# A change to a kernel

A Trainium2 kernel in Tile. Each change is traced through the code before it is run; then its result is given, and at the end why.

## The inputs

From the reference program:

~~~python
D_MODEL = 1024
BATCH = 1
SEQ = 256
DEPTH = 1
GLA_HEADS = 4
GLA_DK = 32
GLA_DV = 64
GLA_GATE_RANK = 16
GLA_TAU = 16.0
GLA_CHUNK = 64
DIFF_HEADS = 4
DIFF_D = 64
DIFF_QBLOCK = 128
RET_HEADS = 4
RET_DK = 64
RET_DV = 64
RET_CHUNK = 128
T5_BUCKETS = 32
T5_MAX_DIST = 128
N_EXPERTS = 32
TOP_K = 4
D_FF = D_MODEL
SWIGLU_LIMIT = 7.0
SWIGLU_ALPHA = 1.702
MOE_BLOCK = 256
PLE_DIM = 256
DEEPNORM_ALPHA = (2 * DEPTH) ** 0.25
DEEPNORM_BETA = (8 * DEPTH) ** -0.25
LN_EPS = 1e-5
HEAD_NORM_EPS = 1e-5
MIX_WIDTH = GLA_HEADS * GLA_DV + DIFF_HEADS * 2 * DIFF_D + RET_HEADS * RET_DV
IN_SPLITS = (GLA_HEADS * GLA_DK, GLA_HEADS * GLA_DK, GLA_HEADS * GLA_DV, GLA_GATE_RANK, GLA_HEADS * GLA_DV,
             DIFF_HEADS * 2 * DIFF_D, DIFF_HEADS * 2 * DIFF_D, DIFF_HEADS * 2 * DIFF_D,
             RET_HEADS * RET_DK, RET_HEADS * RET_DK, RET_HEADS * RET_DV, RET_HEADS * RET_DV)
IN_WIDTH = sum(IN_SPLITS)
kernel_name = "hymba_gla_diff_retnet_moe_deepnorm"
def setup_inputs(seed: int = 0) -> dict:
    key = jax.random.key(seed)
    ks = jax.random.split(key, 24)
    f32 = jnp.float32
    def nrm(k, shape, scale):
        return jax.random.normal(k, shape, f32) * scale
    return {
        "x": nrm(ks[0], (BATCH, SEQ, D_MODEL), 1.0),
        "p": nrm(ks[1], (DEPTH, BATCH, SEQ, PLE_DIM), 1.0),
        "w_in": nrm(ks[2], (DEPTH, D_MODEL, IN_WIDTH), D_MODEL ** -0.5),
        "w_gla_gate": nrm(ks[3], (DEPTH, GLA_GATE_RANK, GLA_HEADS * GLA_DK), GLA_GATE_RANK ** -0.5),
        "b_gla_gate": nrm(ks[4], (DEPTH, GLA_HEADS * GLA_DK), 0.1),
        "gla_norm_g": 1.0 + nrm(ks[5], (DEPTH, GLA_DV), 0.02),
        "diff_lambda": nrm(ks[6], (DEPTH, 4, DIFF_D), 0.1),
        "diff_norm_g": 1.0 + nrm(ks[7], (DEPTH, 2 * DIFF_D), 0.02),
        "w_out": nrm(ks[8], (DEPTH, MIX_WIDTH, D_MODEL), MIX_WIDTH ** -0.5 * DEEPNORM_BETA),
        "rel_bias": nrm(ks[9], (T5_BUCKETS, DIFF_HEADS), 0.5),
        "ln1_g": 1.0 + nrm(ks[10], (DEPTH, D_MODEL), 0.02),
        "ln1_b": nrm(ks[11], (DEPTH, D_MODEL), 0.02),
        "w_router": nrm(ks[12], (DEPTH, D_MODEL, N_EXPERTS), D_MODEL ** -0.5),
        "b_router": nrm(ks[13], (DEPTH, N_EXPERTS), 0.01),
        "w_gate_up": nrm(ks[14], (DEPTH, N_EXPERTS, D_MODEL, 2 * D_FF), D_MODEL ** -0.5),
        "b_gate_up": nrm(ks[15], (DEPTH, N_EXPERTS, 2 * D_FF), 0.01),
        "w_down": nrm(ks[16], (DEPTH, N_EXPERTS, D_FF, D_MODEL), D_FF ** -0.5 * DEEPNORM_BETA),
        "b_down": nrm(ks[17], (DEPTH, N_EXPERTS, D_MODEL), 0.01),
        "w_ple_gate": nrm(ks[18], (DEPTH, D_MODEL, D_MODEL), D_MODEL ** -0.5),
        "b_ple_gate": nrm(ks[19], (DEPTH, D_MODEL), 0.01),
        "w_ple_proj": nrm(ks[20], (DEPTH, PLE_DIM, D_MODEL), PLE_DIM ** -0.5 * DEEPNORM_BETA),
        "ln2_g": 1.0 + nrm(ks[21], (DEPTH, D_MODEL), 0.02),
        "ln2_b": nrm(ks[22], (DEPTH, D_MODEL), 0.02),
    }
def setup_inputs(seed=0):
    import zlib
    import numpy as np
    out = dict(_drawn_inputs(seed))
    spreads = {}
    factors = {'b_gla_gate': 3.85,
     'gla_norm_g': 6.635,
     'diff_norm_g': 3.616,
     'b_router': 3.117,
     'b_gate_up': 8.0,
     'b_down': 8.0,
     'b_ple_gate': 57.266,
     'ln2_g': 7.544,
     'ln2_b': 7.784}
    for name, (base, spread) in spreads.items():
        noise = np.random.default_rng([zlib.crc32(name.encode()), seed]).standard_normal(out[name].shape)
        drawn = base * np.exp(spread * noise) if base else spread * noise
        out[name] = __import__('jax').numpy.asarray(drawn.astype(out[name].dtype))
    for name, factor in factors.items():
        out[name] = (out[name] * factor).astype(out[name].dtype)
    return out
~~~

## The kernel

This version passes the check below. Parts that the changes do not touch are left out, as marked.

~~~python
import math
from contextlib import nullcontext, ExitStack
import numpy as np
import concourse.bass as bass
import concourse.tile as tile
from concourse import mybir
from concourse._compat import with_exitstack
F32 = mybir.dt.float32
F32R = mybir.dt.float32r
BF16 = mybir.dt.bfloat16
I32 = mybir.dt.int32
U32 = mybir.dt.uint32
# ... lines 13 to 16 left out
PSUM = bass.MemoryType.PSUM
P = 128
D = 1024
S = 256
NT = S // P
NK = D // P
NE = 32
NSLOT = 64
NOVER = 32
ALPHA = 2.0 ** 0.25
LAM_INIT = 0.2
EPS = 1e-5
NEG = -1.0e30
LEVELS = (256, 128, 64, 32, 16, 8, 4, 2)
RING = 22
# ... lines 32 to 38 stand in the diff
NRUN = NE
C_DEC = 0
C_COS = C_DEC + 1024
C_SIN = C_COS + 256
C_HSEL = C_SIN + 256
C_BIG = C_HSEL + 6
C_ID = 0
C_IOTA = C_ID + 128
C_TRI = C_IOTA + 64
# ... lines 48 to 65 left out
def shape_constants():
    c = np.zeros((P, C_BIG), np.float32)
    lm = np.zeros((P, 7 * 64), np.int32)
    i = np.arange(P)
    lg = np.log1p(-np.exp2(-5.0 - np.arange(4, dtype=np.float64)))
    rel = (np.arange(256)[None, :] - i[:, None]).astype(np.float64)
    dec = np.where(rel[:, None, :] >= 0, np.exp(np.maximum(rel, 0)[:, None, :] * lg[None, :, None]), 0.0) / 8.0
    c[:, C_DEC:C_DEC + 1024] = dec.reshape(P, 1024)
    pos = np.arange(S, dtype=np.float32)
    lin = np.linspace(0.0, 1.0, 32, dtype=np.float32)
    angle = np.repeat(np.float32(1.0) / (np.float32(10000.0) ** lin), 2).astype(np.float32)
    ph = (pos[:, None] * angle).astype(np.float32)
    sgn = np.where(np.arange(64) % 2 == 0, -1.0, 1.0)
    c[:, C_COS:C_COS + 256] = np.tile(np.cos(ph), (1, 2)).T
    c[:, C_SIN:C_SIN + 256] = np.tile(np.sin(ph) * sgn, (1, 2)).T
    for n, b in enumerate(LEVELS[1:]):
        h = b // 2
        t = np.array([q * b + h + r for q in range(P // b) for r in range(h)])
        same = (i[:, None] // b) == (t[None, :] // b)
        left = (i[:, None] % b) < h
        lm[:, n * 64:(n + 1) * 64] = same & left
    c[:, C_HSEL:C_HSEL + 4] = (i[:, None] // 32) == np.arange(4)[None, :]
    c[:, C_HSEL + 4:C_HSEL + 6] = (i[:, None] // 32) % 2 == np.arange(2)[None, :]
    s = np.zeros((P, C_SMALL), np.float32)
    s[:, C_ID:C_ID + 128] = np.eye(P)
    s[:, C_IOTA:C_IOTA + 64] = np.arange(1, 65)[None, :]
    s[:, C_TRI:C_TRI + 128] = i[:, None] < i[None, :]
    n = np.arange(256)
    nf = np.maximum(n, 1).astype(np.float32)
    large = 16 + (np.log(nf / np.float32(16)) / np.float32(math.log(8.0)) * np.float32(16)).astype(np.int32)
    buck = np.where(n < 16, n, np.minimum(large, 31))
    s[:32, C_BUCK:C_BUCK + 256] = (np.arange(32)[:, None] == buck[None, :])
    return c, s, lm
def lay_out(inp):
    a = {n: np.asarray(inp[n]) for n in _INS}
    r = np.zeros((P, R_ALL), np.float32)
    r[:, R_LN1G:R_LN1G + 8] = a["ln1_g"][0].reshape(8, P).T
    r[:, R_LN1B:R_LN1B + 8] = a["ln1_b"][0].reshape(8, P).T
    r[:, R_PLEB:R_PLEB + 8] = a["b_ple_gate"][0].reshape(8, P).T
# ... lines 105 to 109 left out
    glr = r[:, R_GLR:R_GLR + 256].reshape(P, 8, 32)
    glr[:, :, :16] = a["w_in"][0, :, 512:528].reshape(8, P, 16).transpose(1, 0, 2)
    r[:, R_GLR:R_GLR + 256] = glr.reshape(P, 256)
    for g in range(4):
        r[32 * g:32 * g + 16, R_GG:R_GG + 128] = a["w_gla_gate"][0]
    r[:, R_WR:R_WR + 256] = a["w_router"][0].reshape(8, P, NE).transpose(1, 0, 2).reshape(P, 256)
    r[0, R_RBROW:R_RBROW + NE] = a["b_router"][0]
    big, small, lmask = shape_constants()
    bgu = a["b_gate_up"][0].reshape(NE, 4, 2, P, 2).transpose(3, 4, 2, 1, 0)
    by_rows = lambda m, n: m.reshape(-1, n, P, m.shape[-1]).transpose(0, 2, 1, 3).reshape(-1, P, n * m.shape[-1])
    cols = lambda m, c, n: by_rows(m[:, c:c + n], m.shape[0] // P)[0]
    halves = lambda m, c: np.concatenate([cols(m, c, P), cols(m, c + P, P)], axis=1)
    w_in, w_last, w_pg, w_pp = a["w_in"][0], a["w_down"][0, NE - 1], a["w_ple_gate"][0], a["w_ple_proj"][0]
    return {
        "x": by_rows(a["x"][0], NT)[0], "xT": by_rows(np.ascontiguousarray(a["x"][0].T), NK)[0],
        "pT": by_rows(np.ascontiguousarray(a["p"][0, 0].T), 2)[0],
        "w_in": np.stack([(cols if c in (O_GO, *NATURAL) else halves)(w_in, c, *([256] if c in (O_GO, *NATURAL) else []))
                          for c in ZORDER]),
# ... lines 128 to 134 stand in the diff
        "ln2": np.concatenate([a["ln2_g"], a["ln2_b"]], axis=1), "big": big, "small": small, "lmask": lmask,
    }
@with_exitstack
def kernel_body(ctx, tc, x, xT_in, pT_in, w_in, w_out, diff_lambda, params, bgu_in, w_gate_up,
                      w_down, w_last, b_down, w_ple_gate, w_ple_proj, ln2, big, small, lmask_in, out, debug=None):
    nc = tc.nc
    dbg = debug or {}
    cp = ctx.enter_context(tc.tile_pool(name="cp", bufs=1))
    ring = ctx.enter_context(tc.tile_pool(name="ring", bufs=1))
# ... lines 144 to 154 left out
    loaded = {}
    def want(key, fn, dtype=F32):
        pending.append((key, fn, dtype))
    def aside(fn):
        pending.append((None, fn, None))
    def pump():
        while pending and (free or pending[0][0] is None):
            key, fn, dtype = pending.pop(0)
            if key is None:
                fn()
# ... lines 165 to 167 left out
            loaded[key] = fn(t)
    def done(key):
        loaded.pop(key)
        free.append(where.pop(key))
        pump()
    def temp(key, dtype=F32, pick=-1):
        t, s = slot_tile(dtype, pick)
        where[key] = s
        loaded[key] = t
        return t
    def retake(old, key, dtype=F32):
        loaded.pop(old)
        free.append(where.pop(old))
        return temp(key, dtype)
    def carve(t, *shapes):
        res, o = [], 0
        for sh in shapes:
            n = int(np.prod(sh))
            v = t[:, o:o + n]
            if len(sh) == 2:
                v = v.rearrange("p (a b) -> p a b", a=sh[0])
            o += n
            res.append(v)
        return res
    def load_cols(c, parts):
        def fn(u):
# ... lines 194 to 197 left out
        return fn
    def load_blocks(src, k):
        def fn(u):
            nc.sync.dma_start(u, src)
            return u.rearrange("p (k c) -> p k c", k=k)
        return fn
    def load_halves(src):
        def fn(u):
            for sl in (slice(0, 1024), slice(1024, 2048)):
                nc.sync.dma_start(u[:, sl], src[:, sl])
            return u.rearrange("p (h c w) -> p c h w", h=2, c=8)
        return fn
    def load_flat(src):
        def fn(u):
            nc.sync.dma_start(u, src)
            return u
        return fn
    def load_bd(u):
        nc.sync.dma_start(u[:NE, :D], b_down[0])
        return u[:NE, :D]
# ... lines 218 to 225 left out
    xT = temp("xT").rearrange("p (k t) -> p k t", k=NK)
    def load_first_cols(u):
        xu = xT.rearrange("p k t -> p (k t)")
        for q in range(4):
            sl = slice(512 * q, 512 * q + 512)
# ... lines 231 to 239 left out
    for i in WORDER:
        want(("wo", i), load_blocks(w_out[i], 2))
    want("xs", load_x)
    aside(lambda: load_third())
    room = {3: "act", 5: "swi", 12: "acc", 24: "out"}
    n_want = RING
    for e in range(NRUN + 1):
        units = []
        if e < NRUN:
            units += [(("gu", e, k), load_flat(w_gate_up[0, e, k * P:(k + 1) * P, :])) for k in range(NK)]
        if e >= 1:
            for i in range(4):
# ... lines 252 to 258 stand in the diff
        if e == BIAS_AT:
            units.insert(0, ("bd", load_bd))
        if e == LN2_AT:
            units.append(("ln2", load_ln2))
        if e in PLE_AT:
            i = PLE_AT.index(e)
            if i == 0:
                units += [("x1T", lambda u: u), ("plt", lambda u: load_pT(u))]
            units.append((("ple", i), load_blocks(w_ple_gate[i], NK)))
        for key, fn in units:
# ... lines 269 to 272 left out
            want(key, fn)
# ... lines 274 to 277 left out
    bgu = cp.tile([P, 2, 8, NE], F32, name="bgu")
    epsc = cp.tile([P, 1], F32, name="epsc")
    onec = cp.tile([P, 1], F32, name="onec")
    ident = ci[:, C_ID:C_ID + 128]
    iota = ci[:, C_IOTA:C_IOTA + 64]
    nc.vector.memset(epsc, EPS)
    nc.vector.memset(onec, 1.0)
    xh = temp("xh", F32R).rearrange("p (k t) -> p k t", k=NK)
    xl = temp("xl", F32R).rearrange("p (k t) -> p k t", k=NK)
# ... lines 287 to 289 left out
    A0, A1, qs, kk = carve(t1u, (4, S), (4, P), (S,), (S,))
    qx, cumL, cumG, lx, nab = carve(t2u, (2, S), (S,), (S,), (S,), (S,))
    df2, ks2, qe2 = carve(t3u, (2, S), (2, S), (2, S))
    gvs, rvs, dvs = carve(t4u, (NT, 256), (NT, 256), (NT, 512))
    brev = t4u[:, 1024:2048].rearrange("p (h n) -> p h n", h=4)
    bias, *qp = carve(t5u, (4, 256), (S,), (S,))
    gog, rgg, *a0s = carve(t6u, (2, S), (2, S), (2, S), (2, S))
    dout = t4u[:, 0:1024].rearrange("p (h t) -> p h t", h=4)
    s2, kt2, on2 = [[q[:, i] for i in range(2)] for q in carve(t7u, (2, 2 * S), (2, S), (2, S))]
    s2 = [q.rearrange("p (m t) -> p m t", m=2) for q in s2]
    s3 = [q.rearrange("p (m t) -> p m t", m=2) for q in carve(t6u[:, 1024:2048], (2 * S,), (2 * S,))]
# ... lines 301 to 309 left out
    lfb, lpr, onesr = carve(t2u[:, 1536:2048], (4, 64), (2, 64), (P,))
    onesr = onesr[0:1]
    glr, sw = carve(t5u[:, 1536:2048], (S,), (S,))
# ... lines 313 to 321 left out
    def load_third():
        nc.sync.dma_start(bgu, bgu_in.rearrange("p (m n e) -> p m n e", m=2, n=8))
    pump()
    def keep_warm(n, warm, n_cols=512):
        pwm = ps.tile([P, 512], F32, name="pwm", tag="s", bufs=4)
        for _ in range(n):
            nc.tensor.matmul(pwm[:, :n_cols], warm, warm[:, None, :].to_broadcast([P, n_cols // P, P]), start=True, stop=True)
# ... lines 329 to 332 left out
    for h in range(4):
        sl = slice(2 * h, 2 * h + 2)
        nc.scalar.copy(xh[:, sl, :], xT[:, sl, :])
        nc.vector.tensor_tensor(xl[:, sl, :], xT[:, sl, :], xh[:, sl, :].bitcast(F32), op=ALU.subtract)
    def ps_z(name):
        return ps.tile([P, 512], F32, name=name, tag="z", bufs=4)
    def ps_s(name):
        return ps.tile([P, 512], F32, name=name, tag="s", bufs=4)
    nsplit = [0]
    def split(half):
# ... lines 343 to 346 left out
        nc.scalar.copy(wh, half)
        nc.vector.tensor_tensor(wl, half, wh.bitcast(F32), op=ALU.subtract)
        return wh, wl
    def z_transposed(c):
        u = loaded["z", c].rearrange("p (j k c) -> p j k c", j=2, k=NK)
        pz = ps_z("pzt").rearrange("p (j t) -> p j t", j=2)
        parts = [split(u[:, j]) for j in range(2)]
        done(("z", c))
        for j, (wh, wl) in enumerate(parts):
            for k in range(NK):
                nc.tensor.matmul(pz[:, j, :], wh[:, k, :], xh[:, k, :], start=k == 0, stop=False)
                nc.tensor.matmul(pz[:, j, :], wh[:, k, :], xl[:, k, :], start=False, stop=False)
            for k in range(NK):
                nc.tensor.matmul(pz[:, j, :], wl[:, k, :], xh[:, k, :], start=False, stop=k == NK - 1)
        return pz
    def z_natural(c, o):
        u = loaded["z", c].rearrange("p (k c) -> p k c", k=NK)
        pz = [ps_z("pzn")[:, :256] for _ in range(NT)]
        parts = [split(u[:, 4 * h:4 * h + 4, :]) for h in range(2)]
        done(("z", c))
        for h, (wh, wl) in enumerate(parts):
            for t in range(NT):
                sl = slice(t * P, (t + 1) * P)
# ... lines 370 to 374 left out
        for t in range(NT):
            nc.scalar.copy(o[:, t, :], pz[t])
    def z_unsplit(c):
        u = loaded["z", c].rearrange("p (k c) -> p k c", k=NK)
        pz = [ps_z("pzu")[:, :S] for _ in range(2)]
        for k in range(NK):
            for j in range(2):
                nc.tensor.matmul(pz[j], u[:, k, j * P:(j + 1) * P], xT[:, k, :], start=k == 0, stop=k == NK - 1)
# ... lines 383 to 394 left out
    pgl = ps_s("pgl")
    for k in range(NK):
# ... lines 397 to 401 left out
    pb = ps_s("pb")
# ... lines 403 to 407 left out
    nc.scalar.copy(bext[:, 127:383], pb[:4, :256])
# ... lines 409 to 416 left out
    pga = ps_s("pga")
# ... lines 418 to 423 left out
    nc.vector.scalar_tensor_tensor(lx, nab, -1.0 / 16.0, lx, op0=ALU.mult, op1=ALU.add)
# ... lines 425 to 427 left out
    nc.vector.tensor_tensor_scan(cumL, reset, lx, 0.0, op0=ALU.mult, op1=ALU.add)
    nc.vector.tensor_tensor_scan(cumG, onec.to_broadcast([P, S]), lx, 0.0, op0=ALU.mult, op1=ALU.add)
# ... lines 430 to 433 left out
    pd = ps_s("pd")
# ... lines 435 to 438 left out
    for t, a in ((0, A0), (1, A1)):
        for h in range(4):
            nc.vector.tensor_scalar(a[:, h, :P], ident, dgs[:, t * 4 + h:t * 4 + h + 1], None, op0=ALU.mult)
    def gla_level(n):
# ... lines 443 to 446 left out
        df, ks = df2[:, n % 2, :], ks2[:, n % 2, :]
        dv = df.rearrange("p (n b) -> p n b", b=b)
        nc.vector.tensor_tensor(dv, cv, cv[:, :, hb - 1:hb].to_broadcast([P, S // b, b]), op=ALU.subtract)
        nc.scalar.activation(dv[:, :, :hb], dv[:, :, :hb], AF.Exp, scale=-1.0)
        nc.scalar.activation(dv[:, :, hb:], dv[:, :, hb:], AF.Exp)
        nc.vector.tensor_tensor(ks, kk, df, op=ALU.mult)
        qe = qe2[:, n % 2, :].rearrange("p (h n b) -> p h n b", h=2, b=hb)
        nc.vector.tensor_tensor(qe, qx.rearrange("p h (n b) -> p h n b", b=b)[:, :, :, hb:],
                                dv[:, None, :, hb:].to_broadcast([P, 2, S // b, hb]), op=ALU.mult)
        qf = qe.rearrange("p h n b -> p h (n b)")
        pl = [ps_s("pl") for _ in range(2)]
        rows = [slice(0, 64), slice(64, 128)]
        if b == 256:
            for p, r in enumerate(rows):
                nc.tensor.matmul(pl[p][:, :S], ks[r, :P], qf[r], start=True, stop=True)
            for p in range(2):
                nc.scalar.copy(A0[:, 2 * p:2 * p + 2, P:], pl[p][:, :S].rearrange("p (h t) -> p h t", h=2))
            return
        for t in range(NT):
            for p, r in enumerate(rows):
                nc.tensor.matmul(pl[p][:, t * P:(t + 1) * P], ks[r, t * P:(t + 1) * P], qf[r, :, t * 64:(t + 1) * 64],
                                 start=True, stop=True)
        msk = lmask[:, (n - 1) * 64:n * 64].rearrange("p (n b) -> p n b", b=hb)
        for t, a in ((0, A0), (1, A1)):
            for p in range(2):
                nc.vector.copy_predicated(
                    a[:, 2 * p:2 * p + 2, :P].rearrange("p h (n b) -> p h n b", b=b)[:, :, :, hb:],
                    msk[:, None].to_broadcast([P, 2, P // b, hb]),
# ... lines 475 to 477 left out
    nc.vector.tensor_reduce(ls, lpr, axis=AX.X, op=ALU.add)
# ... lines 479 to 490 left out
    def split_mixed(i):
        v = (gog, dout[:, 0:2], dout[:, 2:4], rgg)[i]
        mh, ml = mix[i]
        ins = nc.scalar.copy(mh, v)
# ... lines 495 to 503 left out
    def diff_start(h, qz, kz):
        q, kt = qp[h % 2], a1s[:, h % 2]
        nc.scalar.activation(q, qz, AF.Copy, scale=0.125)
        nc.scalar.copy(kt, kz)
        pS = dS[h] = [ps_s("pS") for _ in range(2)]
        for t in range(NT):
            nk = (t + 1) * P
            for m in range(2):
                r = slice(m * 64, (m + 1) * 64)
                nc.tensor.matmul(pS[m][:, t * P:t * P + nk], q[r, t * P:(t + 1) * P], kt[r, :nk], start=True, stop=True)
    def diff_softmax(h, t):
        nk = (t + 1) * P
        s = turn3()
        for m in range(2):
            nc.vector.tensor_tensor(s[:, m, :nk], dS[h][m][:, t * P:t * P + nk], bias[:, h, S - nk:], op=ALU.add)
# ... lines 519 to 528 left out
        nc.vector.scalar_tensor_tensor(s[:, 0, :nk], s[:, 0, :nk], sm[:, 0:1], s[:, 1, :nk],
                                       op0=ALU.mult, op1=ALU.add)
        dp[h, t] = s
    def diff_turn(h, t):
        s = dp.pop((h, t))
        pat = ps_s("pat")
# ... lines 535 to 554 left out
    def head_norm(o, po, blk, gcol):
        sq, rs = turn(sq2), turn(rs2)
        nc.scalar.activation(sq, po, AF.Square)
        pm = ps_s("pm")
        nc.tensor.matmul(pm[:, :S], blk, sq, start=True, stop=True)
# ... lines 560 to 564 left out
    def diff_out(*heads):
        pos = {}
        for h in heads:
            a = aT[h].rearrange("p (a b) -> p a b", a=3)
            po = pos[h] = ps_s("po")
            nc.tensor.matmul(po[:, :S], dvs[:, 0, h * P:(h + 1) * P], a[:, 0:2, :], start=True, stop=False)
            nc.tensor.matmul(po[:, P:S], dvs[:, 1, h * P:(h + 1) * P], a[:, 2, :], start=False, stop=True)
        for h in heads:
            head_norm(dout[:, h, :], pos[h][:, :S], blk128, difg)
    def pair_out(v, a0, a1, pr, gcol, gate):
        po = ps_s("po")
# ... lines 576 to 582 left out
        nc.vector.tensor_tensor(gate[:, pr, :], gate[:, pr, :], o, op=ALU.mult)
# ... lines 584 to 590 left out
    for pr in range(2):
        rkt = turn(kt2)
        rotate(pk[:, pr, :], rkt)
        pa = [ps_s("pa") for _ in range(2)]
        for n0, n1, c in ((0, P, 0), (P, S, P)):
            for j in range(2):
                r = slice(j * 64, (j + 1) * 64)
# ... lines 598 to 610 left out
    wrt = par[:, R_WR:R_WR + 256].rearrange("p (k e) -> p k e", k=NK)
    prb = ps_s("prb")
    for k in range(NK):
        nc.tensor.matmul(prb[:1, :NE], par[:, R_LN1B + k:R_LN1B + k + 1], wrt[:, k, :], start=k == 0, stop=k == NK - 1)
    rbr = mp.tile([1, NE], F32, name="rbr")
    nc.vector.tensor_tensor(rbr, prb[:1, :NE], par[0:1, R_RBROW:R_RBROW + NE], op=ALU.add)
    nc.vector.tensor_tensor(wrt, wrt, par[:, R_LN1G:R_LN1G + NK, None].to_broadcast([P, NK, NE]), op=ALU.mult)
    nc.gpsimd.memset(onesr, 1.0)
    prs = ps_s("prs")
    for k in range(NK):
        nc.tensor.matmul(prs[:, :NE], blk128, wrt[:, k, :], start=k == 0, stop=k == NK - 1)
# ... lines 622 to 672 left out
    nc.vector.tensor_reduce(quarters, ident.rearrange("p (g e) -> p e g", g=4), axis=AX.X, op=ALU.add)
    pw = {}
    for t in range(NT):
        for nb in range(2):
            pw[t, nb] = ps_z("pw")
    def project(t, nb, i, kk_, first, last):
        wh, wl = parts[i][kk_]
        mh, ml = mix[i]
        sl = slice(nb * 512, (nb + 1) * 512)
        tk = slice(t * P, (t + 1) * P)
# ... lines 683 to 700 left out
    xnh = cp.tile([P, NT, D], F32R, name="xnh")
    xnl = cp.tile([P, NT, D], F32R, name="xnl")
    identr = cp.tile([P, P], F32R, name="identr")
    nc.scalar.copy(identr, ident)
    def residual(t, nb):
        sl = slice(nb * 512, (nb + 1) * 512)
        nc.vector.scalar_tensor_tensor(xs[:, t, sl], xs[:, t, sl], ALPHA, pw[t, nb], op0=ALU.mult, op1=ALU.add)
# ... lines 708 to 710 left out
    halves = (sr[:, 0:2], sr[:, 2:4], a1s, yT)
    def turn_half(t, nb):
        pt = ps_z("ptx").rearrange("p (k c) -> p k c", k=4)
        v = halves[2 * t + nb].rearrange("p a (b c) -> p (a b) c", b=2)
        for k in range(4):
            tr = nc.tensor.transpose(pt[:, k, :], xs[:, t, (4 * nb + k) * P:(4 * nb + k + 1) * P], ident)
        ev = nc.vector.tensor_copy(v, pt) if t and nb else nc.scalar.copy(v, pt)
        xnT[t, nb] = v
        return tr, ev
    def logits(t, nb):
        tk = slice(t * P, (t + 1) * P)
# ... lines 722 to 724 left out
        if nb:
            (nc.vector.tensor_copy if t else nc.scalar.copy)(lgT[:, tk], plt[t][:, :P])
    def choose(t):
# ... lines 728 to 730 left out
        nc.vector.scalar_tensor_tensor(lt, rsc[:, 0, :], mv[:, 0:1], plg[:, t * NE:(t + 1) * NE],
                                       op0=ALU.mult, op1=ALU.add)
        nc.vector.scalar_tensor_tensor(lt, lt, mv[:, 1:2], rsc[:, 1, :], op0=ALU.mult, op1=ALU.add)
# ... lines 734 to 739 left out
    def normalise(t, mv):
        nmr = mp.tile([P, 1], F32, name="nmr", tag="nmr", bufs=2)
        nc.vector.scalar_tensor_tensor(nmr, mv[:, 0:1], -1.0, mv[:, 1:2], op0=ALU.mult, op1=ALU.mult)
        for nb in range(2):
            sl = slice(nb * 512, (nb + 1) * 512)
            nc.scalar.activation(xs[:, t, sl], xs[:, t, sl], AF.Identity, scale=mv[:, 1:2], bias=nmr)
    parts = {}
    for n, i in enumerate(WORDER):
        u = loaded["wo", i]
# ... lines 749 to 766 left out
    xs = loaded["xs"]
    st = [mp.tile([P, 2, 6], F32, name=f"st1{t}") for t in range(NT)]
    prt = ps_s("prt")
    plt = [ps_s("plt") for _ in range(NT)]
    plg, ppos, pcn = prt[:, 0:2 * NE], prt[:, 2 * NE:4 * NE], prt[:, 4 * NE:5 * NE]
    for t in range(NT):
        for nb in range(2):
# ... lines 774 to 777 left out
        for nb in range(2):
# ... lines 779 to 797 left out
    nc.vector.scalar_tensor_tensor(posm.rearrange("p t e -> p (t e)"), ppos, 1.0, mb.rearrange("p t e -> p (t e)"),
                                   op0=ALU.add, op1=ALU.mult)
    nc.tensor.matmul(pcn, ones, mb[:, 0, :], start=True, stop=False)
    nc.tensor.matmul(pcn, ones, mb[:, 1, :], start=False, stop=True)
    keep_warm(NWARM, ident[:, 0:64].bitcast(BF16), 256)
    def gates():
# ... lines 804 to 812 left out
        nc.vector.tensor_reduce(sx, ex, axis=AX.X, op=ALU.add)
        nc.vector.reciprocal(sx, sx)
        nc.vector.tensor_tensor(G, ex, sx[:, :, None].to_broadcast([P, NT, NE]), op=ALU.mult)
# ... lines 816 to 818 left out
    ep = ctx.enter_context(tc.tile_pool(name="ep", bufs=1))
    rm = {}
    placed = [None]
    xe = ep.tile([P, NK, 4 * NSLOT], F32, name="xe")
    def bind(e):
        if e == 2:
            rm["yh"], rm["yl"] = carve(loaded["out"], (D,), (D,))
            return
        if e == 1:
            rm["yacc"] = loaded["acc"].rearrange("p (t d) -> p t d", t=NT)
            nc.gpsimd.memset(loaded["acc"], 0.0)
# ... lines 830 to 836 stand in the diff
    def affine_evac(o, pg, k, on_vector=0):
        gcol, bcol = par[:, R_LN1G + k:R_LN1G + k + 1], par[:, R_LN1B + k:R_LN1B + k + 1]
        if on_vector:
            nc.vector.tensor_scalar(o, pg, gcol, bcol, op0=ALU.mult, op1=ALU.add)
        else:
            nc.scalar.activation(o, pg, AF.Identity, scale=gcol, bias=bcol)
    def affine_transposed():
        x1T = loaded["x1T"].rearrange("p (k t) -> p k t", k=NK)
        for t in range(NT):
            for q in range(2):
                pt = ps_s("ptx")
                for k in range(4):
                    ch = slice((4 * q + k) * P, (4 * q + k + 1) * P)
# ... lines 850 to 858 left out
    def size_of(g):
        return min(4, NRUN - first_of(g)) if g else 2
    def onehots(g):
        n = size_of(g)
        Pm = ep.tile([P, NT, n, NSLOT], F32R, name="Pm", tag="Pm", bufs=1)
        sh = [P, NT, n, NSLOT]
        placed[0] = nc.vector.tensor_tensor(Pm, iota[:, None, None, :NSLOT].to_broadcast(sh),
                                            posm[:, :, first_of(g):first_of(g) + n, None].to_broadcast(sh),
                                            op=ALU.is_equal)
        return Pm
    def gather(g, Pm):
        n = size_of(g) * NSLOT
        w = 4 if g == 0 else 2
        for q in range(NK // w):
            pg = ps_s("pgx").rearrange("p (k s) -> p k s", k=w)
            for j in range(w):
                ch = slice((w * q + j) * P, (w * q + j + 1) * P)
# ... lines 876 to 884 left out
    def split_stream():
        for t in range(NT):
            nc.scalar.copy(xnh[:, t], xn[:, t])
            nc.vector.tensor_tensor(xnl[:, t], xn[:, t], xnh[:, t].bitcast(F32), op=ALU.subtract)
        done("xs")
    def gather_gates(g, Pm):
        o = 2 * g - first_of(group(2 * g))
        Cm = ep.tile([P, NT, 2, NSLOT], F32, name="Cm", tag="Cm", bufs=1)
        nc.vector.tensor_tensor(Cm, Pm[:, :, o:o + 2].bitcast(F32),
                                G[:, :, 2 * g:2 * g + 2, None].to_broadcast([P, NT, 2, NSLOT]), op=ALU.mult)
        pct = ps_s("pct")
        for t in range(NT):
            nc.tensor.transpose(pct[:, t * P:(t + 1) * P], Cm[:, t].rearrange("p e s -> p (e s)"), ident)
        if 2 * g + 2 == NRUN:
            CT = ep.tile([P, S], F32, name="CT")
            nc.vector.tensor_copy(CT, pct[:, :S])
            return CT
        PT = ep.tile([P, S], F32R, name="PT", tag="PT", bufs=2)
        gate = ep.tile([P, 1], F32, name="gate", tag="gate", bufs=2)
        nc.vector.tensor_scalar(PT, pct[:, :S], 0.0, None, op0=ALU.is_gt)
        nc.vector.tensor_reduce(gate, pct[:, :S], axis=AX.X, op=ALU.add)
        return PT, gate
    def swiglu(act, g, sg, pg, pu, bgu, e):
        sh = list(act.shape)
        bg, bu = (bgu[:, m, :, e:e + 1].to_broadcast(sh) for m in range(2))
        nc.vector.tensor_tensor(g, pg, bg, op=ALU.add)
        nc.vector.tensor_scalar(g, g, 7.0, None, op0=ALU.min)
        nc.scalar.activation(sg, g, AF.Sigmoid, scale=1.702)
        nc.vector.tensor_tensor(act, pu, bu, op=ALU.add)
# ... lines 914 to 927 stand in the diff
            sl = slice(nb * 512, (nb + 1) * 512)
            nc.scalar.activation(yh[:, sl], y[:, sl], AF.Copy, scale=gate)
            nc.vector.scalar_tensor_tensor(yl[:, sl], y[:, sl], gate, yh[:, sl].bitcast(F32),
                                           op0=ALU.mult, op1=ALU.subtract)
        return yh, yl
    def combine_pair(PT, ys):
        yacc = rm["yacc"]
        for t in range(NT):
            for nb in range(2):
                sl = slice(nb * 512, (nb + 1) * 512)
                pcb = ps_s("pcb")
                for i, v in enumerate(ys):
                    nc.tensor.matmul(pcb, PT[:, t * P:(t + 1) * P], v[:, sl], start=i == 0, stop=i == 1)
                nc.vector.tensor_tensor(yacc[:, t, sl], yacc[:, t, sl], pcb, op=ALU.add)
    def expert_up(e, pgu=None, ks=range(NK)):
        c0 = (e - first_of(group(e))) * NSLOT
        pgu = pgu or [ps_z("pgu") for _ in range(2)]
        for k in ks:
            w = loaded["gu", e, k]
            for b in range(2):
                for hf in range(2):
                    nc.tensor.matmul(pgu[b][hf * 64:(hf + 1) * 64, :], xe[:, k, c0:c0 + NSLOT],
                                     w[:, b * 1024 + hf * 512:b * 1024 + (hf + 1) * 512],
                                     start=k == 0, stop=k == NK - 1)
            done(("gu", e, k))
        return pgu
    def expert_evac(pgu):
        gs = rm["gs"]
        nc.scalar.copy(gs[:, 0, :], pgu[0])
        nc.vector.tensor_copy(gs[:, 1, :], pgu[1])
    def expert_act(e):
        gs = rm["gs"]
        pT = [ps_s("ptg"), ps_s("ptu")]
        for m in range(2):
            for j in range(2):
                for b in range(2):
                    n = (j * 2 + b) * 128
                    nc.tensor.transpose(pT[m][:, n:n + 128], gs[:, b, j * 256 + m:j * 256 + m + 255:2], ident)
        act = rm["act"][e % 2]
        v = [q.rearrange("p (n s) -> p n s", n=8) for q in pT]
        swiglu(act, rm["g"], rm["sg"], v[0], v[1], bgu, e)
        return act
    def expert_down(e, act, y):
        py = ps_s("py")
        for f in range(8):
            blk, j = f // 2, f % 2
            w = loaded["dn", e, f // 2]
            for nb in range(2):
                nc.tensor.matmul(py[nb * 64:(nb + 1) * 64, :], act[:, j * 4 + blk, :],
                                 w[:, f % 2, nb * 512:(nb + 1) * 512], start=f == 0, stop=f == 7)
            if f % 2:
                done(("dn", e, f // 2))
        r = (e % 2) * 64
        nc.scalar.copy(y[r:r + 64, 0:512], py[0:64, :])
        nc.vector.tensor_copy(y[r:r + 64, 512:1024], py[64:128, :])
    def over_onehot(pos, tag="Pr"):
        Po = ep.tile([P, NT, NOVER], F32R, name=tag, tag=tag)
        onehot(Po, pos)
        return Po
    def over_gather(Po):
        px = ps_s("pox").rearrange("p (k s) -> p k s", s=64)
        for k in range(NK):
            for t in range(NT):
                for i, v in enumerate((xnh, xnl)):
                    nc.tensor.matmul(px[:, k, :NOVER], v[:, t, k * P:(k + 1) * P], Po[:, t, :],
                                     start=t + i == 0, stop=t + i == NT)
        xo = ep.tile([P, NK, NOVER], F32, name="xo", tag="xo")
        for k in range(NK):
# ... lines 996 to 1017 stand in the diff
        for m in range(2):
            for j in range(2):
                n = (m * 2 + j) * 128
                nc.tensor.transpose(pT[:, n:n + 128], gs[:, j * 256 + m:j * 256 + m + 255:2], ident)
        v = pT.rearrange("p (m n s) -> p m n s", m=2, n=8)
        go, sgo = (ep.tile([P, 8, NOVER], F32, name=n, tag=n) for n in ("go", "sgo"))
        swiglu(act, go, sgo, v[:, 0], v[:, 1], bgu, e)
    def over_down(act, weight, CTo):
        py = ps_s("pyo")
        for f in range(8):
            blk, j = f // 2, f % 2
# ... lines 1029 to 1043 stand in the diff
        nc.vector.tensor_scalar(po, posm[:, :, e], float(NSLOT), None, op0=ALU.subtract)
        return po
    def load_count(c, engines=mybir.ALL_ENGINES):
        ins, vals = nc.values_load_multi_w_load_instructions(
            c, engines=engines, min_val=0, max_val=S,
            skip_runtime_bounds_check_because="a sum of 256 zeros and ones")
        for i in ins:
            tc.keep_in_program_order(i)
        return vals[0]
    def general():
        n_max = load_count(cnt[0:1, NE:NE + 1])
        with tc.If(n_max > NSLOT + NOVER):
            gp = ep.tile([P, 2, NT, NE], F32, name="gp")
            gsf = rm["gs"].rearrange("p a b -> p (a b)")
            gb, tmp = (gsf[:, i * 512:(i + 1) * 512].rearrange("p (m n e) -> p m n e", m=2, n=8) for i in range(2))
            wst = [rm["y"][:, i * 512:(i + 1) * 512] for i in range(2)]
            gc = ep.tile([1, NE], I32, name="gc")
            nc.vector.tensor_scalar(gp[:, 0], posm, float(NSLOT + NOVER), None, op0=ALU.subtract)
            nc.vector.tensor_copy(gp[:, 1], G)
            nc.vector.tensor_copy(gb, bgu)
            nc.vector.tensor_copy(gc, cnt[:, :NE])
            with tc.For_i(0, NRUN, 1) as ie:
                n = load_count(gc[0:1, 0:1])
                pos = ep.tile([P, NT], F32, name="opos", tag="opos", bufs=3)
                nc.vector.tensor_copy(pos, gp[:, 0, :, 0])
                with tc.If(n > NSLOT + NOVER):
                    with tc.For_i(0, (n - (NSLOT + 1)) // NOVER, 1):
                        def up(k, b):
                            w = wst[b % 2]
                            nc.gpsimd.dma_start(w, w_gate_up[0, bass.ds(ie, 1), k * P:(k + 1) * P,
                                                           b * 512:(b + 1) * 512].squeeze(0))
                            return w
                        def down(f, q):
                            w = wst[q % 2][:, :256]
                            nc.gpsimd.dma_start(w, w_down[bass.ds(ie, 1), f // 2, :,
# ... lines 1079 to 1085 stand in the diff
                    v = tl.rearrange("p a b e -> p (a b) e")
                    m = tmp.rearrange("p a b e -> p (a b) e")[:, :v.shape[1], :]
                    nc.vector.tensor_copy(m, v)
                    nc.vector.tensor_copy(v[:, :, :NE - 1], m[:, :, 1:])
                ti = ep.tile([1, NE], I32, name="gti")
                nc.vector.tensor_copy(ti, gc)
                nc.vector.tensor_copy(gc[:, :NE - 1], ti[:, 1:])
    def load_pT(u):
        pT, w0, w1, sg = carve(u, (2, S), (2, 256), (2, 256), (2, S))
        nc.sync.dma_start(pT.rearrange("p k t -> p (k t)"), pT_in)
        return pT, (w0, w1), sg
    def load_proj(i):
        nc.sync.dma_start(loaded["plt"][1][i % 2].rearrange("p k c -> p (k c)"), w_ple_proj[i])
    def ple(i, x1T):
        w = loaded["ple", i]
        pT, wps, sg = loaded["plt"]
        wp = wps[i % 2]
        pg = ps_z("pleg").rearrange("p (j t) -> p j t", j=2)
        pj = ps_z("plej").rearrange("p (j t) -> p j t", j=2)
        for j in range(2):
            sl = slice(j * P, (j + 1) * P)
            for k in range(NK):
                nc.tensor.matmul(pg[:, j, :], w[:, k, sl], x1T[:, k, :], start=k == 0, stop=k == NK - 1)
# ... lines 1109 to 1113 left out
        nc.vector.scalar_tensor_tensor(sg, x1T[:, 2 * i:2 * i + 2, :], ALPHA, sg, op0=ALU.mult, op1=ALU.add)
    def ple_add(i):
        sg = loaded["plt"][2]
        pt = ps_s("plet").rearrange("p (t c) -> p t c", t=NT)
        for t in range(NT):
            for j in range(2):
                nc.tensor.transpose(pt[:, t, j * P:(j + 1) * P], sg[:, j, t * P:(t + 1) * P], ident)
        ysl = rm["yacc"][:, :, i * 256:(i + 1) * 256]
        nc.vector.tensor_tensor(ysl, ysl, pt, op=ALU.add)
    def output_bias():
        bd, yacc = loaded["bd"], rm["yacc"]
        GT = ep.tile([NE, S], F32, name="GT", tag="xo")
        pgt = ps_s("pgt")
        for t in range(NT):
            nc.tensor.transpose(pgt[:NE, t * P:(t + 1) * P], G[:, t, :], ident)
        nc.vector.tensor_copy(GT, pgt[:NE, :S])
        for t in range(NT):
            for nb in range(2):
                sl = slice(nb * 512, (nb + 1) * 512)
                pb = ps_s("pbd")
                nc.tensor.matmul(pb, GT[:, t * P:(t + 1) * P], bd[:, sl], start=True, stop=True)
                nc.vector.tensor_tensor(yacc[:, t, sl], yacc[:, t, sl], pb, op=ALU.add)
        done("bd")
    def broadcast_ln2():
        u = loaded["ln2"]
        ones2 = ep.tile([1, P], F32, name="ones2", tag="xo")
        nc.vector.memset(ones2, 1.0)
        for q in range(4):
            sl = slice(q * 512, (q + 1) * 512)
            pl = ps_s("pl2")
            nc.tensor.matmul(pl, ones2, u[0:1, sl], start=True, stop=True)
            nc.scalar.copy(u[:, sl], pl)
# ... lines 1146 to 1148 left out
    n_of, gates_of = {}, {}
    gs_of, act_of, ov_of = {}, {}, {}
    weighed = None
    def count(e):
        n_of[e] = load_count(cnt[0:1, e:e + 1], COMPUTE)
    with tc.issue_after(placed[0].ins):
        gates()
    tc.keep_in_program_order(nc.scalar.preload_act_table_set("sigmoid_and_others"))
    if "G" in dbg:
        nc.gpsimd.dma_start(dbg["G"], G)
    count(0)
    ov_of[0] = over_pos(0)
    hot_o = over_onehot(ov_of[0])
    embedded = None
# ... lines 1163 to 1170 stand in the diff
            count(e + 1)
            ov_of[e + 1] = over_pos(e + 1)
            hot_o = over_onehot(ov_of[e + 1])
        if e == 1:
            act_of[0] = expert_act(0)
        if e < NRUN and e % 2 == 0:
            gates_of[e // 2] = gather_gates(e // 2, hot)
        if weighed:
            combine_pair(*weighed)
            weighed = None
        if embedded is not None:
            ple_add(embedded)
# ... lines 1183 to 1188 stand in the diff
            expert_up(e, gs_of[e], range(2 if e == 1 else NK // 2, NK))
        if e < 3:
            bind(e)
        if e == 0:
            expert_evac(gs_of.pop(e))
            split_stream()
        if e + 1 < NRUN and group(e + 1) != group(e):
            hot = onehots(group(e + 1))
            gather(group(e + 1), hot)
        if e >= 1:
            pos, acto = ov_of.pop(e - 1)
            with tc.If(n_of.pop(e - 1) > NSLOT):
                over_down(acto, dn_part(e - 1), over_scatter(pos, G[:, :, e - 1]))
        if e == GENERAL_AT:
            general()
        if e == LN2_AT + 1:
            broadcast_ln2()
        if e >= 1:
            f = e - 1
            if f % 2 == 0:
                y = rm["y"]
            if f == NRUN - 1:
                break
            expert_down(f, act_of.pop(f), y)
        if e == NRUN - 1:
            expert_up(e, gs_of[e], range(NK // 2, NK))
        if 0 < e < NRUN:
            expert_evac(gs_of.pop(e))
            act_of[e] = expert_act(e)
        if e == NRUN - 1:
            tc.keep_in_program_order(nc.scalar.preload_act_table_set("natural_log_exp_and_others"))
        if e >= 1 and f % 2 == 1:
            PT, gate = gates_of.pop(f // 2)
            weighed = PT, weigh(gate, y)
        if e in PLE_AT:
            i = PLE_AT.index(e)
            if i == 0:
                x1T = affine_transposed()
            ple(i, x1T)
            embedded = i
            if i == 3:
                done("x1T")
    f = NRUN - 1
    act = act_of.pop(f)
# ... lines 1233 to 1258 stand in the diff
        if i + 1 < len(blocks):
            last_down(*blocks[i + 1])
        last_combine(i, c0, n)
    mvs = [layer_norm_scale(stt[t], ep) for t in range(NT)]
    for t in range(NT):
        for nb in range(2):
            sl = slice(nb * 512, (nb + 1) * 512)
            nc.vector.scalar_tensor_tensor(yacc[:, t, sl], yacc[:, t, sl], mvs[t][:, 0:1], l2t[:, 0, sl],
                                           op0=ALU.subtract, op1=ALU.mult)
            nc.vector.scalar_tensor_tensor(yacc[:, t, sl], yacc[:, t, sl], mvs[t][:, 1:2], l2t[:, 1, sl],
                                           op0=ALU.mult, op1=ALU.add)
            nc.sync.dma_start(out[0, t * P:(t + 1) * P, sl], yacc[:, t, sl])
# ... lines 1271 to 1273 left out
def kernel(**inputs):
# ... lines 1275 to 1278 left out
    for name, a in lay_out(inputs).items():
        a = np.ascontiguousarray(a)
# ... lines 1281 to 1283 left out
    o = nc.dram_tensor("out_0_dram", (1, S, D), F32, kind="ExternalOutput").ap()
# ... lines 1285 to 1288 left out
~~~

## The check

Each version is built for the chip and then run in the instruction-level simulator with its race detector on. The run must end, and the outputs must be finite and agree with the reference within bounds. A version can fail by a data race, a semaphore race, a deadlock, NaN or inf, wrong values, a read of memory that it has not written, or a refusal by the build. The simulator fills memory that was never written with NaN and refuses most reads of bytes that still belong to an earlier tile. Tile gives a tile its slot at its first write; tiles of one tag take their slots in the order in which the code first writes them, while other ready work may be reordered; a deadlock over slots is found when the kernel is built.

## Change 1, to the kernel above

~~~diff
--- before.py
+++ after.py
@@ -32,7 +32,7 @@
 NWARM = 30
 BIG = 3.0e38
 BIAS_AT = 3
-LN2_AT = 27
+LN2_AT = 15
 WORDER = (0, 3, 1, 2)
 PLE_AT = (9, 10, 11, 12)
 GENERAL_AT = 19
@@ -128,7 +128,8 @@
         "w_out": by_rows(a["w_out"][0], 2),
         "diff_lambda": a["diff_lambda"], "params": r, "bgu": bgu.reshape(P, 512),
         "w_gate_up": a["w_gate_up"], "w_down": np.stack([by_rows(w, 2) for w in a["w_down"][0]]),
-        "w_last": np.stack([cols(w_last, 256 * i, 256) for i in range(3)] + [halves(w_last, 768)]),
+        "w_last": np.stack([*cols(w_last, 0, 512).reshape(P, 2, 2048).transpose(1, 0, 2), cols(w_last, 512, 256),
+                            halves(w_last, 768)]),
         "b_down": a["b_down"],
         "w_ple_gate": np.stack([cols(w_pg, 256 * i, 256) for i in range(4)]),
         "w_ple_proj": np.stack([cols(w_pp, 256 * i, 256) for i in range(4)]),
@@ -252,7 +253,7 @@
                 if e < NRUN:
                     fn = load_blocks(w_down[e - 1, i], 2)
                 else:
-                    fn = load_halves(w_last[i]) if i == 3 else load_blocks(w_last[i], NK)
+                    fn = load_halves(w_last[i]) if i == 3 else load_blocks(w_last[i], 4 if i < 2 else NK)
                 units.append((("dn", e - 1, i), fn))
         if e == NRUN - 1:
             units = units[:4] + units[8:] + units[4:8]
@@ -830,7 +831,7 @@
             return
         rm["gs"], *rm["act"] = carve(loaded["act"], (2, 512), (8, NSLOT), (8, NSLOT))
         rm["g"], rm["sg"], rm["y"] = carve(loaded["swi"], (8, NSLOT), (8, NSLOT), (D,))
-        rm["yo"] = loaded["swi"][:, :D]
+        rm["yo"], rm["CTo"], rm["Po"] = carve(loaded["swi"], (256,), (S,), (NT, 4 * NOVER))
     def onehot(o, pos, eng=nc.vector):
         for t in range(NT):
             eng.tensor_scalar(o[:, t], iota[:, :o.shape[-1]], pos[:, t:t + 1], None, op0=ALU.is_equal)
@@ -914,14 +915,6 @@
         nc.vector.tensor_scalar(act, act, 7.0, -7.0, op0=ALU.min, op1=ALU.max)
         nc.vector.scalar_tensor_tensor(act, act, 1.0, g, op0=ALU.add, op1=ALU.mult)
         nc.vector.tensor_tensor(act, act, sg, op=ALU.mult)
-    def combine(CTp, y):
-        yacc = rm["yacc"]
-        for t in range(NT):
-            for nb in range(2):
-                sl = slice(nb * 512, (nb + 1) * 512)
-                pcb = ps_s("pcb")
-                nc.tensor.matmul(pcb, CTp[:, t * P:(t + 1) * P], y[:, sl], start=True, stop=True)
-                nc.vector.tensor_tensor(yacc[:, t, sl], yacc[:, t, sl], pcb, op=ALU.add)
     def weigh(gate, y):
         yh, yl = rm["yh"], rm["yl"]
         for nb in range(2):
@@ -996,22 +989,22 @@
             affine_evac(xo[:, k, :], px[:, k, :NOVER], k)
         return xo
     def over_scatter(pos, gate):
-        Po = ep.tile([P, NT, NOVER], F32, name="Po", tag="Po")
-        onehot(Po, pos)
-        for t in range(NT):
-            nc.vector.tensor_scalar(Po[:, t, :], Po[:, t, :], gate[:, t:t + 1], None, op0=ALU.mult)
+        Po = rm["Po"].rearrange("p t (q s) -> p t q s", q=4)
+        for t in range(NT):
+            nc.vector.tensor_scalar(Po[:, t], iota[:, None, :NOVER].to_broadcast([P, 4, NOVER]), pos[:, t:t + 1],
+                                    gate[:, t:t + 1], op0=ALU.is_equal, op1=ALU.mult)
         pct = ps_s("poc")
         for t in range(NT):
-            nc.tensor.transpose(pct[:NOVER, t * P:(t + 1) * P], Po[:, t, :], ident)
-        CTo = ep.tile([NOVER, S], F32, name="CTo", tag="xo")
-        nc.vector.tensor_copy(CTo, pct[:NOVER, :S])
+            nc.tensor.transpose(pct[:, t * P:(t + 1) * P], Po[:, t].rearrange("p q s -> p (q s)"), ident)
+        CTo = rm["CTo"]
+        nc.vector.tensor_copy(CTo, pct[:, :S])
         return CTo
-    def over_up(act, xo, weight, bgu, e):
-        pgu = ps_z("pgo")
-        for k in range(NK):
+    def over_up(pgu, xo, weight, ks):
+        for k in ks:
             for b in range(4):
                 nc.tensor.matmul(pgu[b * 32:(b + 1) * 32, :], xo[:, k, :], weight(k, b),
                                  start=k == 0, stop=k == NK - 1, tile_position=(0, b * 32))
+    def over_act(act, pgu, bgu, e):
         gs = ep.tile([P, 512], F32, name="gso", tag="gso")
         nc.scalar.copy(gs, pgu)
         pT = ps_s("pto")
@@ -1029,15 +1022,24 @@
             for q in range(4):
                 nc.tensor.matmul(py[q * 32:(q + 1) * 32, :256], act[:, j * 4 + blk, :], weight(f, q),
                                  start=f == 0, stop=f == 7, tile_position=(0, q * 32))
-        yo = rm["yo"][:NOVER]
-        for q in range(4):
-            nc.vector.tensor_copy(yo[:, q * 256:(q + 1) * 256], py[q * 32:(q + 1) * 32, :256])
-        combine(CTo, yo)
+        yo = rm["yo"]
+        nc.scalar.copy(yo, py[:, :256])
+        yacc = rm["yacc"]
+        for t in range(NT):
+            pcb = [ps_s("pcbo") for _ in range(2)]
+            for q in range(4):
+                r = slice(q * 32, (q + 1) * 32)
+                nc.tensor.matmul(pcb[q // 2][:, q % 2 * 256:(q % 2 + 1) * 256], CTo[r, t * P:(t + 1) * P], yo[r],
+                                 start=True, stop=True, tile_position=(q * 32, 0))
+            for nb in range(2):
+                sl = slice(nb * 512, (nb + 1) * 512)
+                nc.vector.tensor_tensor(yacc[:, t, sl], yacc[:, t, sl], pcb[nb], op=ALU.add)
     def gu_part(e):
         return lambda k, b: loaded["gu", e, k][:, b * 512:(b + 1) * 512]
     def dn_part(e):
         if e == NRUN - 1:
-            return lambda f, q: loaded["dn", e, q][:, f, :]
+            return lambda f, q: loaded["dn", e, q if q > 1 else f // 4][:, f if q > 1 else f % 4,
+                                                                       *([] if q > 1 else [slice(q * 256, (q + 1) * 256)])]
         return lambda f, q: loaded["dn", e, f // 2][:, f % 2, q * 256:(q + 1) * 256]
     def over_pos(e):
         po = ep.tile([P, NT], F32, name="opos", tag="opos", bufs=3)
@@ -1079,7 +1081,9 @@
                                                         (f % 2) * 1024 + q * 256:(f % 2) * 1024 + (q + 1) * 256].squeeze(0))
                             return w
                         acto = ep.tile([P, 8, NOVER], F32, name="acto", tag="acto", bufs=2)
-                        over_up(acto, over_gather(over_onehot(pos, "Pg")), up, gb, 0)
+                        pgo = ps_z("pgo")
+                        over_up(pgo, over_gather(over_onehot(pos, "Pg")), up, range(NK))
+                        over_act(acto, pgo, gb, 0)
                         over_down(acto, down, over_scatter(pos, gp[:, 1, :, 0]))
                         nc.vector.tensor_scalar(pos, pos, float(NOVER), None, op0=ALU.subtract)
                 for tl in (gp, gb):
@@ -1163,8 +1167,10 @@
     for e in range(NRUN + 1):
         if e < NRUN:
             acto = ep.tile([P, 8, NOVER], F32, name="acto", tag="acto", bufs=2)
+            pgo = ps_z("pgo")
             with tc.If(n_of[e] > NSLOT):
-                over_up(acto, over_gather(hot_o), gu_part(e), bgu, e)
+                xo = over_gather(hot_o)
+                over_up(pgo, xo, gu_part(e), range(NK // 2))
             ov_of[e] = (ov_of[e], acto)
             gs_of[e] = expert_up(e, None, range(2 if e == 1 else NK // 2))
         if e + 1 < NRUN:
@@ -1183,6 +1189,10 @@
             if embedded == 3:
                 done("plt")
             embedded = None
+        if e < NRUN:
+            with tc.If(n_of[e] > NSLOT):
+                over_up(pgo, xo, gu_part(e), range(NK // 2, NK))
+                over_act(acto, pgo, bgu, e)
         if e == BIAS_AT:
             output_bias()
         if e < NRUN - 1:
@@ -1233,26 +1243,26 @@
     l2t = loaded["ln2"].rearrange("p (a d) -> p a d", a=2)
     yacc = rm["yacc"]
     CTl = gates_of.pop(f // 2)
-    blocks = [(0, 256), (256, 256), (512, 256), (768, 128), (896, 128)]
+    blocks = [(0, 512), (512, 256), (768, 128), (896, 128)]
     stt = [ep.tile([P, len(blocks), 6], F32, name=f"st{t}") for t in range(NT)]
     def last_down(c0, n):
-        w, h = loaded["dn", f, c0 // 256], n // 2
-        w = w[:, :, c0 % 256 // P] if n == P else w
+        h = n // 2
         py = ps_z("pyl")
         for c in range(8):
             blk, j = c // 2, c % 2
+            w = loaded["dn", f, c // 4 if n == 512 else c0 // 256]
+            w = w[:, c % 4] if n == 512 else w[:, c] if n == 256 else w[:, c, c0 % 256 // P]
             for hf in range(2):
-                nc.tensor.matmul(py[hf * 64:(hf + 1) * 64, :h], act[:, j * 4 + blk, :],
-                                 w[:, c, hf * h:(hf + 1) * h], start=c == 0, stop=c == 7)
+                nc.tensor.matmul(py[hf * 64:(hf + 1) * 64, :h], act[:, j * 4 + blk, :], w[:, hf * h:(hf + 1) * h],
+                                 start=c == 0, stop=c == 7)
         nc.scalar.copy(y[64:128, c0:c0 + h], py[0:64, :h])
         nc.vector.tensor_copy(y[64:128, c0 + h:c0 + n], py[64:128, :h])
     def last_combine(i, c0, n):
         sl = slice(c0, c0 + n)
-        pcb = ps_s("pcbl").rearrange("p (t c) -> p t c", t=NT)
-        for t in range(NT):
-            nc.tensor.matmul(pcb[:, t, :n], CTl[:, t * P:(t + 1) * P], y[:, sl], start=True, stop=True)
-        nc.vector.tensor_tensor(yacc[:, :, sl], yacc[:, :, sl], pcb[:, :, :n], op=ALU.add)
-        for t in range(NT):
+        pcb = [ps_s("pcbl") for _ in range(NT)]
+        for t in range(NT):
+            nc.tensor.matmul(pcb[t][:, :n], CTl[:, t * P:(t + 1) * P], y[:, sl], start=True, stop=True)
+            nc.vector.tensor_tensor(yacc[:, t, sl], yacc[:, t, sl], pcb[t][:, :n], op=ALU.add)
             nc.vector.bn_stats(stt[t][:, i, :], yacc[:, t, sl])
     last_down(*blocks[0])
     for i, (c0, n) in enumerate(blocks):
~~~

### Trace

1. The hunks in order.
- `LN2_AT` 27 to 15: the "ln2" ring slot and `broadcast_ln2` move earlier.
- `w_last`: blocks 0 and 1 become row halves of columns 0:512.
- The load of those blocks uses k=4.
- `bind`: `yo` (256), `CTo` (256), `Po` (2×128) are carved from the "swi" slot.
- `combine` is removed.
- `over_scatter`: `Po` is replicated over four groups, the transpose is 128 wide, and `CTo` moves to "swi". `over_up` splits into `over_up` and `over_act`.
- `over_down`: `yo` is [128, 256], with four row-tiled matmuls into two "s" tiles.
- `dn_part` for expert 31 is reindexed.
- `general` allocates its own `pgo`.
- Main loop: `pgo` (tag "z") is allocated outside the `If`; the first `If` does k 0..3 and a second `If` does k 4..7 plus `over_act`.
- Tail: four blocks, new `last_down` and `last_combine`.

2. Layout of `w_last`. `cols(w_last, 0, 512)` is [P, 8·512], with k outer. `reshape(P, 2, 2048).transpose(1, 0, 2)` gives two [P, 2048] blocks, holding k 0..3 and k 4..7. The stack has four entries of 2048 columns. `load_blocks(w_last[i], 4)` views them as [P, 4, 512]. In `last_down(0, 512)`, c=0 reads block 0 row 0, c=5 reads block 1 row 1, c=7 block 1 row 3; h=256, so `py[..., :256]` fits a bank. For (512, 256), `c0 // 256` is 2 and `w[:, c]` is [P, 256]. For (896, 128) the block is 3 and the half is 1. In `dn_part`, q=1, f=6 gives block 1, row 2, columns 256:512, which is right; q=2 gives `[:, f]` of block 2. The indices agree with the layout.

3. The new `over_scatter`. `Po[:, t]` is [P, 4, 32], written by `tensor_scalar` with two fp32 pointer scalars from SBUF, `pos` and `gate`. The transpose puts slot s of group q at partition 32q+s of `pct`, columns 0:256, and `CTo` copies all 128 partitions. These views alias `g` (columns 0:512) and `sg` (512:1024) of the same tile. At iteration e the previous `expert_act(e-1)` has been issued and the next comes after the `If`, and the tile's own dependencies order them. `yo` at 0:256, `CTo` at 256:512 and `Po` at 512:768 do not overlap each other, nor `y` at 1024:2048.

4. The "z" slots, `bufs=4`. At e=0: `pgo` is first written inside the first `If`, then `expert_up` takes two `pgu`. That is three live tiles. The second `If` ends with `nc.scalar.copy(gs, pgu)`, the last read of `pgo`. At e=1, `gs_of[0]` was evacuated at e=0, so again three. At e=9, `ple` takes `pleg` and `plej` after `expert_evac(gs_of.pop(e))`, and at e=10 `pgo` and two `pgu` need three slots while the `ple` pair drains on readers already issued. No slot waits on a later instruction.

5. Does the split accumulation into `pgo` survive? `start=k == 0` is set per quadrant b at k=0 only. Between the two `If` blocks the matmuls of `expert_up`, `gather_gates` and `combine_pair` write other live tiles, hence other banks, so the written-bits of `pgo` stay set. k=4..7 add onto them, and `stop` falls at k=7. Both `If` blocks test the same `n_of[e] > NSLOT`, so the second half never runs without the first. The first `If` reads `loaded["gu", e, 0..3]` before `expert_up` calls `done` on them; the second reads 4..7 before the later `expert_up` range. For e=1 the first range is 0..1 and the later one 2..7, which still comes after both `If` blocks.

6. Is `xo` intact at the second `If`? It has tag "xo", one slot in `ep`, shared with `GT` and `ones2`. The old `CTo` of that tag has gone to "swi". Between the two `If` blocks stand `expert_up`, `count`, `over_pos` (tag "opos"), `over_onehot` (tag "Pr"), `expert_act` (at e=1), `gather_gates`, `combine_pair` and `ple_add`, none of tag "xo". `output_bias` follows the second `If`, and `broadcast_ln2` at e=16 comes later in the iteration too. `general` at e=19 takes its own `xo` after the second `If`. So the tag is written and released in code order. How the builder treats a tile first written in one `If` and read in another is a matter the Trainium skill does not say.

7. `LN2_AT = 15`. The "ln2" unit is queued after the units of e=15 and `broadcast_ln2` needs `loaded["ln2"]` at e=16. The queue is first in, first out, and the "gu" units of e=16, queued behind it, are already in use by then. The slot is held longer, as it was from e=27 onward in a ring with the same per-expert demand. The lines that count the ring are left out.

8. The new matmuls in `over_down`. `pcb = [ps_s("pcbo") for _ in range(2)]`, and the output is `pcb[q // 2][:, q % 2 * 256:(q % 2 + 1) * 256]` with `tile_position=(q * 32, 0)`. By hand for t=0:
- q=0: rows 0:32, `pcb[0]` columns 0:256, partitions 0:128.
- q=1: rows 32:64, `pcb[0]` columns 256:512, partitions 0:128.
- q=2: rows 64:96, `pcb[1]` columns 0:256.
- q=3: rows 96:128, `pcb[1]` columns 256:512.
The tile positions match the start partitions of `CTo[r]` and `yo[r]`, so each operand is legal. The values would be right: nothing accumulates, and the second `start=True` clears bits, not data.

9. Do q=0 and q=1 collide? A [128, 512] fp32 tile is 2 KiB per partition, one bank. Both matmuls write all four quadrants of that bank, from different row tiles. The Trainium skill, page "PSUM — Partial Sum Buffer", states that different row tiles cannot access one bank at the same time, that software must synchronise them, and that two such writes of one tiling mode into one bank and quadrant raise the collision error at 4 or more fp32 columns per matmul. The Trainium skill, page "TensorE: Matmul & The Clock Gate", states that matmuls in distinct row groups run concurrently, starting a few nanoseconds apart. The two instructions are adjacent on TensorE, write disjoint columns, share no data dependency, and have only queue order between them. No printed line puts a wait there. The other row-tiled places (`pl[p]`, `pS[m]`, `pa`) give each row tile its own tile; this one pairs two per tile. The same holds for q=2 with q=3, and for t=1.

10. Does the block run? It sits under `n_of.pop(e - 1) > NSLOT`. There are 256·4 = 1024 assignments over 32 experts, a mean of 32, and the threshold is 64. Router logits have about unit spread and `b_router` is 0.01·3.117, about 0.03. With independent tokens a count above 64 would be rare; tokens are correlated through the mixer's output, whose norm gains are scaled by 6.6 and 3.6, so attention outputs share a common component that can skew routing. The counts cannot be formed from the code. The effort spent on splitting this path suggests that some expert overflows.

11. The tail. `last_combine` takes two "s" tiles per block, each one matmul of at most 512 columns, read by VectorE after it. `bn_stats` now sees 512 columns and unequal blocks, as unequal blocks existed before; `layer_norm_scale` is left out. `y[64:128, 0:512]` is written by the two copies before `last_combine(0, ...)` reads it.

12. Weighing. Layout, slots, bits and aliasing close. The one fault is step 9: two row tiles writing one bank with nothing between them. It is certain whenever an expert exceeds 64 tokens, and absent from the run if none does and the build accepts it. A build refusal over tiles crossing `If` blocks is possible but rests on unknown behaviour. The forecast is a PSUM bank conflict between the q=0 and q=1 matmuls of `over_down`.

Verdict before the run: it fails with a data race (chance of passing: 27 in 100).

### Result

The version failed with a data race.

~~~text
PsumBankConflict: PSUM bank conflict (core 0): PE WRITE(pcbo_9692) and the earlier PE WRITE(pcbo_9692) both use PSUM bank 3, partitions 0-31, and nothing orders them: the earlier instruction is PE instruction #3014 and engine PE is only synchronized with PE instructions through #3013. PSUM collision: two Tensor Engine matmuls from different row tiles (stationary operands at SBUF partitions 0 and 32, tiling mode 32x128) write the same PSUM bank quadrant (partitions 0-127 and 0-127) without ordering. The PE array runs different row tiles of one tiling mode concurrently; on trn2 this is NRT error 1004 (PSUM_COLLISION) at 4 or more fp32 columns per matmul and silently wrong sums at 1-2 columns.
Prior Instruction I-9694 :  PE Matmult wait:S[Activation_49]>=618 out=[dt.float32@pcbo_9692_set:[[512, 128], [1, 256]]] in=[dt.float32@u62_1843_set:[[2048, 32], [1, 256]], dt.float32@u62_1843_set+256:[[2048, 32], [1, 128]]] start_tensor_calc=True stop_tensor_calc=True tile_size=(32, 128) tile_position=(0, 0) 
Current Instruction I-9695 :  PE Matmult out=[dt.float32@pcbo_9692_set+256:[[512, 128], [1, 256]]] in=[dt.float32@u62_1843_set+65536:[[2048, 32], [1, 256]], dt.float32@u62_1843_set+65792:[[2048, 32], [1, 128]]] start_tensor_calc=True stop_tensor_calc=True tile_size=(32, 128) tile_position=(32, 0)  update:S[PE_49]+=2
~~~

## Trying a fix

Step 9 found this. `pcbo_9692` is `pcb[0]`; I-9694 is q=0 and I-9695 is q=1, row tiles at partitions 0 and 32, writing bank 3 in the same quadrants. Each row tile needs its own bank; both `t` blocks of one q may share it.

~~~diff
--- before.py
+++ after.py
@@ -1026,13 +1026,12 @@
         nc.scalar.copy(yo, py[:, :256])
         yacc = rm["yacc"]
-        for t in range(NT):
-            pcb = [ps_s("pcbo") for _ in range(2)]
-            for q in range(4):
-                r = slice(q * 32, (q + 1) * 32)
-                nc.tensor.matmul(pcb[q // 2][:, q % 2 * 256:(q % 2 + 1) * 256], CTo[r, t * P:(t + 1) * P], yo[r],
+        for q in range(4):
+            r = slice(q * 32, (q + 1) * 32)
+            pcb = ps_s("pcbo").rearrange("p (t c) -> p t c", t=NT)
+            for t in range(NT):
+                nc.tensor.matmul(pcb[:, t, :], CTo[r, t * P:(t + 1) * P], yo[r],
                                  start=True, stop=True, tile_position=(q * 32, 0))
-            for nb in range(2):
-                sl = slice(nb * 512, (nb + 1) * 512)
-                nc.vector.tensor_tensor(yacc[:, t, sl], yacc[:, t, sl], pcb[nb], op=ALU.add)
+            ysl = yacc[:, :, q * 256:(q + 1) * 256]
+            nc.vector.tensor_tensor(ysl, ysl, pcb, op=ALU.add)
     def gu_part(e):
         return lambda k, b: loaded["gu", e, k][:, b * 512:(b + 1) * 512]
~~~

Each q now writes a separate "s" tile, so no two row tiles meet in one bank without the VectorE read between them. The two matmuls of one q share a row tile and write disjoint columns; the second `start=True` clears bits only. Four tiles fit `bufs=4`, and each is freed by the add that follows it. The added view has the shape used in `ple_add`. The remaining risk is a later fault in the tail that the early stop hid. Chance of passing: 86 in 100.

The patched version passed the check.

The patched version passed, which bears out the cause; it was not run on a chip. The patch cures the fault, since each row tile writes a tile of its own. The sentence "Each row tile needs its own bank" above is stricter than the rule: a wait between the two writes would also do. It keeps the change's four row-tiled matmuls per `t` and its single `yo` copy. It reorders the loops so that one add covers both `t` blocks of a q. No other printed place was found to need mending.

## Why change 1 failed

The deciding rule is from the Trainium skill, page "PSUM — Partial Sum Buffer": different row tiles may not access one bank at once, disjoint columns do not help, and software must order them. Before the change, `combine` read only `CTo` and `yo` at partitions 0:32, so its matmuls were all in one row tile.

The fault would be expected on a chip too: that page reports error 1004 at 4 or more fp32 columns, and these matmuls write 256 (not run on a chip).

The trace in hindsight. Step 9 decided it, from the q=0 and q=1 outputs set out in step 8; both hold. Step 4 slips in saying that the second `If` ends with `nc.scalar.copy(gs, pgu)`: `over_act` goes on with transposes and `swiglu`; the copy is still the last read of `pgo`, so the slot count stands. The result bears on step 10: an `over_down` was reached, under `n_of.pop(e - 1) > NSLOT` or in `general` (the message does not say which), and both need an expert above 64 tokens, so some expert exceeds that count. It also settles the doubt of steps 6 and 12: the build accepted `xo` and `pgo` crossing two `If` blocks. Step 7 rested on left-out ring lines, step 11 on the left-out `layer_norm_scale`, and step 9's mention of `pa` on left-out matmul lines. The patched version, which differs from the failing one only in `over_down`, keeps the changed ring order and tail, and passed.

To carry over. When a change adds matmuls with different row `tile_position` values, list the PSUM tile each one writes; two row tiles of one tiling mode that write the same quadrants of one tile of a single bank collide even at disjoint columns, so give each row tile its own tile or put a wait or an explicit drain between the two writes.
